# A change to a kernel

A Trainium2 kernel in raw Bass. Each change is traced through the code before it is run; then its result is given, and at the end why.

## The inputs

From the reference program:

~~~python
D_MODEL = 2048
BATCH = 1
SEQ = 256
DEPTH = 1
HEAD_DIM = 128
N_HEAD_SLOTS = 8
DILATED_GROUPS = ((128, 1), (512, 4), (2048, 16))
N_GROUPS = len(DILATED_GROUPS)
ATTN_WIDTH = N_HEAD_SLOTS * HEAD_DIM
POOL_WINDOWS = (2, 4, 8, 16)
N_POOL_GROUPS = len(POOL_WINDOWS)
POOL_WIDTH = D_MODEL // 2
POOL_GROUP = POOL_WIDTH // N_POOL_GROUPS
N_BRANCHES = 2
SPLIT_SIZES = (N_GROUPS * ATTN_WIDTH,
               N_GROUPS * ATTN_WIDTH,
               N_GROUPS * ATTN_WIDTH,
               ATTN_WIDTH,
               POOL_WIDTH,
               POOL_WIDTH,
               N_BRANCHES * D_MODEL)
IN_WIDTH = sum(SPLIT_SIZES)
DEEPNORM_ALPHA = (2.0 * DEPTH) ** 0.25
DEEPNORM_BETA = (8.0 * DEPTH) ** -0.25
LN_EPS = 1e-5
NEG_INF = -1e30
kernel_name = "hybrid_dilated_attn_pool_gated_deepnorm"
_drawn_inputs = setup_inputs
def setup_inputs(seed: int = 0) -> dict:
    key = jax.random.key(seed)
    ks = jax.random.split(key, 11)
    f32 = jnp.float32
    x = jax.random.normal(ks[0], (BATCH, SEQ, D_MODEL), f32)
    w_in = jax.random.normal(ks[1], (DEPTH, D_MODEL, IN_WIDTH), f32) * D_MODEL ** -0.5
    b_gate = jax.random.normal(ks[2], (DEPTH, N_BRANCHES * D_MODEL), f32) * 0.02
    w_pool = jax.random.normal(ks[3], (DEPTH, N_POOL_GROUPS, POOL_GROUP, POOL_GROUP), f32) * POOL_GROUP ** -0.5
    pool_scale = 1.0 + 0.02 * jax.random.normal(ks[4], (DEPTH, POOL_WIDTH), f32)
    w_proj_attn = jax.random.normal(ks[5], (DEPTH, ATTN_WIDTH, D_MODEL), f32) * ATTN_WIDTH ** -0.5 * DEEPNORM_BETA
    w_proj_pool = jax.random.normal(ks[6], (DEPTH, POOL_WIDTH, D_MODEL), f32) * POOL_WIDTH ** -0.5 * DEEPNORM_BETA
    w_out = jax.random.normal(ks[7], (DEPTH, D_MODEL, D_MODEL), f32) * D_MODEL ** -0.5 * DEEPNORM_BETA
    ln_gamma = 1.0 + 0.02 * jax.random.normal(ks[8], (DEPTH, D_MODEL), f32)
    ln_beta = 0.02 * jax.random.normal(ks[9], (DEPTH, D_MODEL), f32)
    return {"x": x, "w_in": w_in, "b_gate": b_gate, "w_pool": w_pool, "pool_scale": pool_scale,
            "w_proj_attn": w_proj_attn, "w_proj_pool": w_proj_pool, "w_out": w_out,
            "ln_gamma": ln_gamma, "ln_beta": ln_beta}
def setup_inputs(seed=0):
    import zlib
    import numpy as np
    out = dict(_drawn_inputs(seed))
    spreads = {}
    factors = {'b_gate': 8.0,
     'pool_scale': 8.0,
     'w_proj_attn': 3.109,
     'ln_gamma': 2.862,
     'ln_beta': 2.783}
    for name, (base, spread) in spreads.items():
        noise = np.random.default_rng([zlib.crc32(name.encode()), seed]).standard_normal(out[name].shape)
        drawn = base * np.exp(spread * noise) if base else spread * noise
        out[name] = __import__('jax').numpy.asarray(drawn.astype(out[name].dtype))
    for name, factor in factors.items():
        out[name] = (out[name] * factor).astype(out[name].dtype)
    return out
~~~

## The kernel

This version passes the check below. Parts that the changes do not touch are left out, as marked.

~~~python
from contextlib import ExitStack
import numpy as np
import concourse.bass as bass
from concourse import mybir
F32 = mybir.dt.float32
F32R = mybir.dt.float32r
ALU = mybir.AluOpType
ACT = mybir.ActivationFunctionType
P = 128
SEQ = 256
D_MODEL = 2048
HEADS = 8
HEAD_DIM = 128
DILATED = ((128, 1), (512, 4), (2048, 16))
GROUPS = len(DILATED)
POOL_WINDOWS = (2, 4, 8, 16)
POOL_GROUP = 256
POOL_WIDTH = D_MODEL // 2
POOL_TILES = POOL_WIDTH // P
POOL_STEPS = 4
POOL_COEFS = POOL_STEPS + 1
LN_EPS = 1e-5
ALPHA = 2.0 ** 0.25
SCALE = HEAD_DIM ** -0.5
NEG_INF = -1e30
TT = SEQ // P
KT = D_MODEL // P
OT = D_MODEL // P
HALF = KT // 2
CHUNK = KT * P
RING = 3
AHEAD = 2
WARM_UP = 17
A_STEPS, A_CHUNKS = HEADS, 12
B_STEPS, B_CHUNKS = 4, 12
A_BANKED = A_CHUNKS - GROUPS - 1
POOL_MAP = A_STEPS * A_CHUNKS
B_FIRST = POOL_MAP + 1
C_FIRST = B_FIRST + B_STEPS * B_CHUNKS
CHUNKS = C_FIRST + OT
BLOCK = 512
ROWS = 5
BLOCKS = D_MODEL // BLOCK
BLOCK_CHUNKS = OT // BLOCKS
BLOCK_KT = KT // BLOCK_CHUNKS
FROM = 1
V_FIRST, Z_ATTN, U_POOL, Z_POOL = 6, 9, 10, 11
SCORES_AFTER, SOFTMAX_SUM, PT_AFTER, PT_SPLIT = 6, 7, 8, 9
assert V_FIRST % RING == 0 and GROUPS == RING
S0 = GROUPS * P
THIRD = 512 + GROUPS * SEQ
S1 = GROUPS * SEQ
PTW = SEQ + P
PAD = 16
def banked(j):
    return j - min(max(j - V_FIRST, 0), GROUPS) - int(j > U_POOL)
def layer_kernel(nc, xt_d, x_d, stream_d, bias_d, scale_d, gamma_d, rows_d, row_kind_d, ident_d, mask_d,
                 coef_d, inv_d, out_d):
    with ExitStack() as ctx:
        def sem(name):
            return ctx.enter_context(nc.semaphore(name))
        def psum(name, shape):
            return ctx.enter_context(nc.psum_tensor(name, shape, F32))
        arena = ctx.enter_context(nc.sbuf_tensor("arena", [P, 206 * 256], F32))
# ... lines 65 to 67 left out
        def place(at, items):
            made = []
            for name, shape, dt in items:
                made.append(nc.alloc_sbuf_tensor_at(name, [P] + shape, dt, offset=at))
                at += 4 * int(np.prod(shape))
            return at, made
# ... lines 74 to 105 left out
        _, (xt_raw,) = place(at_phase, [("xt_raw", [KT, SEQ], F32)])
        _, (zeros,) = place(at_ya, [("zeros", [512], F32R)])
        end_b, (yp, merged) = place(at_phase, [
            ("yp", [POOL_TILES, 2, SEQ], F32R), ("merged", [OT, 2, SEQ], F32R)])
        _, (yp_f,) = place(end_b - 2 * 2 * SEQ * 4, [("yp_f", [2, 2 * SEQ], F32)])
        _, (res,) = place(at_p, [("res", [TT, D_MODEL], F32)])
        _, (gamma, rows) = place(at_ya, [("gamma", [D_MODEL], F32), ("rows", [D_MODEL], F32)])
        _, (rows_hi, rows_signed) = place(at_phase, [
            ("rows_hi", [D_MODEL], F32), ("rows_signed", [D_MODEL], F32)])
        _, (shift_rows, row_parts) = place(at_szp, [
            ("shift_rows", [TT, P], F32R), ("row_parts", [D_MODEL], F32R)])
        assert max(end_a, end_b) <= nc.sbuf_usable_end, (end_a, end_b, nc.sbuf_usable_end)
        proj_ps = psum("proj_ps", [P, 2, 512])
# ... lines 119 to 123 left out
        def block_sum(c, t):
            return (value_ps, mixed_ps)[t] if c % 2 == 0 else attn_ps[:, (2 + t) * 512:(3 + t) * 512]
        def norm_shift(t, c):
            if t == 0:
                return attn_ps[:, c * 512:(c + 1) * 512] if c < 2 else proj_ps[:, c - 2, :]
            return block_sum(c // 2, c % 2)
        x_landed = [sem(f"x_landed{q}") for q in range(4)]
        consts_landed = sem("consts_landed")
        tail_landed = sem("tail_landed")
        first_half_landed = [sem(f"first_half_landed{n}") for n in range(2)]
        raw_landed = [sem(f"raw_landed{s}") for s in range(RING)]
        zeros_ready = sem("zeros_ready")
        x_hi_done = sem("x_hi_done")
        x_lo_done = sem("x_lo_done")
        hi_split = sem("hi_split")
        lo_split = sem("lo_split")
        chunk_done = sem("chunk_done")
        act_evac = sem("act_evac")
# ... lines 142 to 176 left out
        N_CONSTS = 6
        CONSTS = 16 * N_CONSTS
        block = ctx.enter_context(nc.Block())
        def landed(eng, n, j, i, per):
            eng.wait_ge(raw_landed[(n + j) % RING], 16 * ((n + j) // RING + 1) + i * (16 * per // RING))
        @block.sync
        def _(sp):
            def load(slot, chunk):
                sp.dma_start(w_raw[:, slot, :], stream_d[chunk, :, :]).then_inc(raw_landed[slot], 16)
            def load_x(q):
                sp.dma_start(xt_raw[:, 4 * q:4 * q + 4, :], xt_d[q, :, :, :]).then_inc(x_landed[q], 16)
            def load_half(n, half):
                cols = slice(half * HALF * P, (half + 1) * HALF * P)
                sp.dma_start(w_raw[:, n, cols], stream_d[n, :, cols]).then_inc(
                    (first_half_landed[n], raw_landed[n])[half], 16)
            load_x(0)
            load_half(0, 0)
            load_x(1)
            load_half(0, 1)
            load_x(2)
            load_x(3)
            load_half(1, 0)
            load_half(1, 1)
            load(2, 2)
            for dst, src in ((ident[:, :], ident_d), (coef[:, :], coef_d), (gate_bias[:, :], bias_d),
                             (pool_scale[:, :], scale_d), (mask[:, :], mask_d), (inv[:, :, :], inv_d)):
                sp.dma_start(dst, src).then_inc(consts_landed, 16)
            whole = (CHUNKS - RING) // RING
            with sp.Fori(0, whole) as i:
                for j in range(RING):
                    sp.wait_ge(lo_split, i * (2 * RING) + 2 * (j + 1))
                    sp.dma_start(w_raw[:, j, :],
                                 stream_d[bass.ds(i * RING + (RING + j), 1), :, :]
                                 .rearrange("a p n -> (a p) n")).then_inc(raw_landed[j], 16)
            for n in range(RING * (whole + 1), CHUNKS):
                sp.wait_ge(lo_split, 2 * (n - RING + 1))
                load(n % RING, n)
            for n in range(TT * BLOCKS):
                sp.wait_ge(out_ready, n + 1)
                t, cols = n // BLOCKS, slice(n % BLOCKS * BLOCK, (n % BLOCKS + 1) * BLOCK)
                sp.dma_start(out_d[t, :, cols], res[:, t, cols]).then_inc(out_landed, 16)
            sp.wait_ge(out_landed, 16 * TT * BLOCKS)
        @block.tensor
        def _(pe):
            mm, turn = nc.tensor.matmul, nc.tensor.transpose
            ring_hi = w_hi[:, :, :].rearrange("p r c -> p (r c)")
            ring_lo = w_lo[:, :, :].rearrange("p r c -> p (r c)")
            def product(out, a_hi, a_lo, b_hi, b_lo, first=True, last=True):
                mm(out, a_hi, b_hi, start=first, stop=False)
                mm(out, a_hi, b_lo, start=False, stop=False)
                return mm(out, a_lo, b_hi, start=False, stop=last)
            def chunk(n, j, i, per, moving, between=None):
                slot = (n + j) % RING
                for half in range(2):
                    pe.wait_ge(lo_split, 2 * (n + j) + half + 1 + i * (2 * per))
                    for k in range(half * HALF, (half + 1) * HALF):
                        if between:
                            between(k)
                        bank, tile, first, last = moving(k)
                        cols = slice(k * P, (k + 1) * P)
                        done = product(bank, w_hi[:, slot, cols], w_lo[:, slot, cols],
                                       tile[:, 0, :], tile[:, 1, :], first, last)
                done.then_inc(chunk_done, 1)
            def next_bank(j, i):
                pe.wait_ge(proj_free, FROM + banked(j) + i * A_BANKED)
                if j == Z_POOL:
                    pe.wait_ge(u_copied, i + 1)
            def from_x(bank):
                return lambda k: (proj_ps[:, bank, 0:SEQ], xt[:, k, :, :], k == 0, k == KT - 1)
            def x_arrives(k):
                if k % 4 == 0:
                    pe.wait_ge(x_lo_done, k // 4 + 1)
            def scores(i):
                pe.wait_ge(proj_free, FROM + V_FIRST + i * A_BANKED)
                pe.wait_ge(pt_split, FROM + i * GROUPS)
                q = slice(0, P)
                for g in range(GROUPS):
                    out = (attn_ps[:, 0:512] if g < 2 else attn_ps[:, THIRD:THIRD + 2 * P]).rearrange(
                        "p (a c) -> p a c", a=2)
                    cols = slice(g * P, (g + 1) * P) if g < 2 else q
                    mm(out[:, :, cols], q_hi[:, g, q], keys[:, g, :, 0:P], start=True, stop=False)
                    mm(out[:, 1, cols], q_lo[:, g, q], keys[:, g, 0, 0:P], start=False, stop=True)
                q = slice(P, SEQ)
                for g in range(GROUPS):
                    at = 512 + g * SEQ
                    done = product(attn_ps[:, at:at + SEQ], q_hi[:, g, q], q_lo[:, g, q],
                                   keys[:, g, 0, :], keys[:, g, 1, :])
                done.then_inc(scores_ready, 1)
            def turn_probs(i):
                pe.wait_ge(consts_landed, CONSTS)
                pe.wait_ge(probs_ready, i * 2 + 2)
                for g in range(GROUPS):
                    at = g * 512
                    turn(attn_ps[:, at:at + P], s_sb[:, g * P:(g + 1) * P], ident[:, :])
                    for kt in range(2):
                        src = S0 + g * SEQ + kt * P
                        done = turn(attn_ps[:, at + P + kt * P:at + 2 * P + kt * P],
                                    s_sb[:, src:src + P], ident[:, :])
                    done.then_inc(pt_ready, 1)
            def values(j, i):
                n = V_FIRST + j
                pe.wait_ge(lo_split, 2 * n + 2 + i * (2 * A_CHUNKS))
                if j == 0:
                    pe.wait_ge(v_split, FROM + i * TT)
                before, upto = j * KT // GROUPS, (j + 1) * KT // GROUPS
                for k in range(before, upto):
                    cols = slice(k * GROUPS * P, (k + 1) * GROUPS * P)
                    for t in range(TT):
                        tokens = slice(t * P, (t + 1) * P)
                        done = product(v_ps[t][:, :], xt[:, k, 0, tokens], xt[:, k, 1, tokens],
                                       ring_hi[:, cols], ring_lo[:, cols], k == 0, k == KT - 1)
                    if j > 0 and k == before:
                        done.then_inc(chunk_done, 1)
                if j == GROUPS - 1:
                    done.then_inc(chunk_done, 1)
            def mix(i):
                pe.wait_ge(pt_split, FROM + i * GROUPS + GROUPS)
                pe.wait_ge(v_split, FROM + i * TT + TT)
                pe.wait_ge(mixed_free, FROM + i)
                for g in range(GROUPS):
                    v = slice(g * P, (g + 1) * P)
                    for kt in range(TT):
                        queries, cols = ((slice(0, SEQ), slice(0, SEQ)), (slice(P, SEQ), slice(SEQ, PTW)))[kt]
                        done = product(mixed_ps[:, queries], v_hi[:, kt, v], v_lo[:, kt, v],
                                       pt[:, g, 0, cols], pt[:, g, 1, cols],
                                       g == 0 and kt == 0, g == GROUPS - 1 and kt == TT - 1)
                done.then_inc(mixed_ready, 1)
            pe.wait_ge(zeros_ready, 1)
            for _ in range(WARM_UP):
                mm(mixed_ps[:, :], zeros[:, 0:P], zeros[:, :], start=True, stop=True)
            pe.sem_inc(chunk_done, FROM)
            with pe.Fori(0, A_STEPS) as i:
                for j in range(A_CHUNKS):
                    if V_FIRST <= j < V_FIRST + GROUPS:
                        values(j - V_FIRST, i)
                    else:
                        chunk(0, j, i, A_CHUNKS, from_x(j % 2), x_arrives if j == 0 else None)
                    next_bank(j, i)
                    if j == SCORES_AFTER:
                        scores(i)
                    if j == PT_AFTER:
                        turn_probs(i)
                mix(i)
            pe.wait_ge(lo_split, 2 * POOL_MAP + 2)
            pe.wait_ge(pool_split, POOL_TILES)
            slot = POOL_MAP % RING
            for g in range(POOL_TILES // 2):
                for m in range(2):
                    for kk in range(2):
                        cols = slice((g * 2 + kk) * POOL_GROUP + m * P, (g * 2 + kk) * POOL_GROUP + (m + 1) * P)
                        last = product(attn_ps[:, g * 512 + m * SEQ:g * 512 + (m + 1) * SEQ],
                                       w_hi[:, slot, cols], w_lo[:, slot, cols],
                                       p_hi[:, 2 * g + kk, :], p_lo[:, 2 * g + kk, :],
                                       first=(kk == 0), last=(kk == 1))
                last.then_inc(pool_ready if g < POOL_TILES // 2 - 1 else chunk_done, 1)
            pe.wait_ge(proj_free, FROM + A_STEPS * A_BANKED)
            def from_y(k):
                bank, kk = k // HALF, k % HALF
                return (proj_pair[:, bank, :], (ya, yp)[bank][:, kk, :, :],
                        kk == 0, kk == HALF - 1)
            with pe.Fori(0, B_STEPS) as i:
                for j in range(B_CHUNKS):
                    d, z = j // 3, j % 3
                    if z < 2:
                        pe.wait_ge(tanh_done, 2 * A_STEPS + 2 * (d - 1) + z + 1 + i * (2 * B_STEPS))
                        chunk(B_FIRST, j, i, B_CHUNKS, from_x(z))
                    else:
# ... lines 344 to 347 left out
            def out_products(n, kk, t):
                c, k = (n - C_FIRST) // BLOCK_CHUNKS, (n - C_FIRST) % BLOCK_CHUNKS * BLOCK_KT + kk
                cols, tokens = slice(kk * BLOCK, (kk + 1) * BLOCK), slice(t * P, (t + 1) * P)
                if k == 0 and c >= 2:
                    pe.wait_ge(rows_added, TT * (c - 2) + t + 1)
                return product(block_sum(c, t)[:, :], merged[:, k, 0, tokens], merged[:, k, 1, tokens],
                               w_hi[:, n % RING, cols], w_lo[:, n % RING, cols], k == 0, k == KT - 1)
# ... lines 355 to 365 left out
            for t in range(TT):
                for kk in range(BLOCK_KT):
                    done = out_products(CHUNKS - 1, kk, t)
                done.then_inc((first_rows_done, chunk_done)[t], 1)
            def turn_row(t):
                pe.wait_ge(shift_ready, t + 1)
                turn((value_ps, mixed_ps)[t][0:ROWS, 0:P], shift_parts[:, t, 0:ROWS],
                     ident[:, :]).then_inc(row_turned, 1)
            def shift_product(t, c):
                mm(norm_shift(t, c)[:, :], shift_rows[0:ROWS, t, :], row_parts[0:ROWS, c * BLOCK:(c + 1) * BLOCK],
                   start=True, stop=True).then_inc(norm_shift_ready, 1)
            turn_row(0)
            pe.wait_ge(rows_split, 1)
# ... lines 379 to 386 left out
        @block.scalar
        def _(act):
            activation = nc.scalar.activation
            def hi_part(slot, half):
                cols = slice(half * HALF * P, (half + 1) * HALF * P)
                activation(w_hi[:, slot, cols], w_raw[:, slot, cols], ACT.Copy).then_inc(hi_split, 1)
            def split_hi(n, j, i, per):
                landed(act, n, j, i, per)
                if n or j >= RING or per:
                    act.wait_ge(chunk_done, FROM + n + j - AHEAD + i * per)
                for half in range(2):
                    hi_part((n + j) % RING, half)
            def projected(n, j, i, per):
                act.wait_ge(chunk_done, FROM + n + j + 1 + i * per)
            for q in range(4):
                act.wait_ge(x_landed[q], 16)
                activation(xt[:, 4 * q:4 * q + 4, 0, :], xt_raw[:, 4 * q:4 * q + 4, :],
                           ACT.Copy).then_inc(x_hi_done, 1)
                if q < 2:
                    act.wait_ge((first_half_landed[0], raw_landed[0])[q], 16)
                    hi_part(0, q)
            for half in range(2):
                act.wait_ge((first_half_landed[1], raw_landed[1])[half], 16)
                hi_part(1, half)
            def exp_probs(i):
                act.wait_ge(max_ready, i + 1)
                for t, cols in ((0, slice(0, S0)), (1, slice(S0, S0 + S1))):
                    activation(s_sb[:, cols], s_sb[:, cols], ACT.Exp, bias=nmax[:, t:t + 1], scale=SCALE,
                               accum_out=den[:, t:t + 1]).then_inc(exp_done, 1)
            def v_hi_parts(i):
                act.wait_ge(chunk_done, FROM + V_FIRST + GROUPS + i * A_CHUNKS)
                for t in range(TT):
                    activation(v_hi[:, t, :], v_ps[t][:, :], ACT.Copy).then_inc(v_hi_done, 1)
            with act.Fori(0, A_STEPS) as i:
                for j in range(A_CHUNKS):
                    if j == SOFTMAX_SUM:
                        exp_probs(i)
                    if j == PT_SPLIT:
                        for g in range(GROUPS):
                            act.wait_ge(pt_ready, i * GROUPS + g + 1)
                            activation(pt[:, g, 0, :], attn_ps[:, g * 512:g * 512 + PTW],
                                       ACT.Copy).then_inc(pt_hi_done, 1)
                    split_hi(0, j + AHEAD, i, A_CHUNKS)
                    if j == V_FIRST + GROUPS - 1:
                        v_hi_parts(i)
                    if j < V_FIRST:
                        projected(0, j, i, A_CHUNKS)
                        activation((q_hi[:, j // 2, :], keys[:, j // 2, 0, :])[j % 2],
                                   proj_ps[:, j % 2, 0:SEQ], ACT.Copy).then_inc(act_evac, 1)
                    if j in (Z_ATTN, Z_POOL):
                        projected(0, j, i, A_CHUNKS)
                        activation(th_gate[:, int(j == Z_POOL), :], proj_ps[:, j % 2, 0:SEQ], ACT.Tanh,
                                   scale=0.5).then_inc(tanh_done, 1)
                    if j == U_POOL:
                        projected(0, j, i, A_CHUNKS)
                        activation(u_pad[:, PAD:PAD + SEQ], proj_ps[:, j % 2, 0:SEQ],
                                   ACT.Copy).then_inc(u_copied, 1)
            split_hi(POOL_MAP, AHEAD, 0, 0)
            act.wait_ge(chunk_done, FROM + POOL_MAP + 1)
            act.dma_start(res[:, :, :], x_d).then_inc(tail_landed, 16)
            for g in range(POOL_TILES // 2):
                act.wait_ge(yp_f_ready, 2 * g + 2)
                activation(yp[:, 2 * g:2 * g + 2, 0, :],
                           yp_f[:, g % 2, :].rearrange("p (m s) -> p m s", m=2), ACT.Copy).then_inc(yp_hi_done, 1)
            act.wait_ge(bias_ready, 1)
            with act.Fori(0, B_STEPS) as i:
                for j in range(B_CHUNKS):
                    split_hi(B_FIRST, j + AHEAD, i, B_CHUNKS)
                    if j % 3 < 2:
                        projected(B_FIRST, j, i, B_CHUNKS)
                        act.wait_ge(pair_free, FROM + j // 3 + i * B_STEPS)
                        activation(th_gate[:, j % 3, :], proj_ps[:, j % 3, 0:SEQ], ACT.Tanh,
                                   bias=half_bias[:, bass.ds(i * 4 + ((j % 3) * OT + j // 3), 1)],
                                   scale=0.5).then_inc(tanh_done, 1)
            act.wait_ge(chunk_done, FROM + C_FIRST)
            act.dma_start(gamma[:, :], gamma_d).then_inc(tail_landed, 16)
            act.dma_start(rows[0:ROWS, :], rows_d).then_inc(tail_landed, 16)
            act.dma_start(row_kind[0:ROWS, 0:2], row_kind_d).then_inc(tail_landed, 16)
            whole = (OT - AHEAD) // RING
            with act.Fori(0, whole) as i:
# ... lines 467 to 478 left out
        def _(dve):
# ... lines 480 to 483 left out
                def ready(self):
                    dve.wait_ge(vec, self.count + (self.i * self.per if self.per else 0))
                def add(self, ins):
                    ins.then_inc(vec, 1)
                    self.count += 1
                def link(self, ins):
                    self.add(ins)
                    self.ready()
            chain = Chain()
            for counted in (proj_free, pt_split, v_split, mixed_free, pair_free):
                dve.sem_inc(counted, FROM)
            def lo_part(slot, half):
                cols = slice(half * HALF * P, (half + 1) * HALF * P)
                tt(w_lo[:, slot, cols], w_raw[:, slot, cols], w_hi[:, slot, cols].bitcast(F32),
                   ALU.subtract).then_inc(lo_split, 1)
            def split_lo(n, j, i, per):
                slot = (n + j) % RING
                for half in range(2):
                    dve.wait_ge(hi_split, 2 * (n + j) + half + 1 + i * (2 * per))
                    lo_part(slot, half)
            def freed(j, i):
                dve.wait_ge(proj_free, FROM + banked(j) + 1 + i * A_BANKED)
            def silu_doubled(dst, z, j, i):
                dve.wait_ge(tanh_done, z + 1 + i * 2)
                stt(out=dst, in0=th_gate[:, z, :], scalar=1.0, in1=proj_ps[:, j % 2, 0:SEQ],
                    op0=ALU.add, op1=ALU.mult).then_inc(proj_free, 1)
            nc.vector.memset(zeros[:, :].bitcast(F32), 0.0).then_inc(zeros_ready, 1)
            for q in range(4):
                dve.wait_ge(x_hi_done, q + 1)
                tt(xt[:, 4 * q:4 * q + 4, 1, :], xt_raw[:, 4 * q:4 * q + 4, :],
                   xt[:, 4 * q:4 * q + 4, 0, :].bitcast(F32), ALU.subtract).then_inc(x_lo_done, 1)
                if q < 2:
                    dve.wait_ge(hi_split, q + 1)
                    lo_part(0, q)
            split_lo(0, 1, 0, 0)
            for pad in (u_pad, pool_a, pool_b):
                chain.add(nc.vector.memset(pad[:, 0:PAD], 0.0))
            chain.ready()
            def masked_max(i):
# ... lines 523 to 533 left out
                chain.link(tt(smax[:, 0:1], smax[:, 0:1], smax[:, 2:3], ALU.max))
                ts(nmax[:, 0:2], smax[:, 0:2], -SCALE, None, ALU.mult).then_inc(max_ready, 1)
            def normalise(i):
                dve.wait_ge(exp_done, i * 2 + 2)
                chain.link(nc.vector.reciprocal(rden[:, 0:2], den[:, 0:2]))
                for t, cols in ((0, slice(0, S0)), (1, slice(S0, S0 + S1))):
                    ts(s_sb[:, cols], s_sb[:, cols], rden[:, t:t + 1], None, ALU.mult).then_inc(probs_ready, 1)
            def pool(h):
                src = u_pad
                for k, dst in enumerate((pool_a, pool_b, pool_a, pool_b)):
                    back = PAD - 2 ** k
                    chain.link(stt(out=dst[:, PAD:PAD + SEQ], in0=src[:, back:back + SEQ],
                                   scalar=coef[:, bass.ds(h * POOL_COEFS + k, 1)],
                                   in1=src[:, PAD:PAD + SEQ], op0=ALU.mult, op1=ALU.add))
                    src = dst
                chain.link(tt(pool_a[:, PAD:2 * PAD], src[:, PAD:2 * PAD], tile_of(inv, h), ALU.mult))
                chain.add(tt(sum_f[:, 0:PAD], pool_a[:, PAD:2 * PAD], u_pad[:, PAD:2 * PAD], ALU.subtract))
                chain.link(stt(out=sum_f[:, PAD:SEQ], in0=src[:, 2 * PAD:PAD + SEQ],
                               scalar=coef[:, bass.ds(h * POOL_COEFS + POOL_STEPS, 1)],
                               in1=u_pad[:, 2 * PAD:PAD + SEQ], op0=ALU.mult, op1=ALU.subtract))
                chain.link(copy(tile_of(p_hi, h), sum_f[:, :]))
                tt(tile_of(p_lo, h), sum_f[:, :], tile_of(p_hi, h).bitcast(F32), ALU.subtract).then_inc(pool_split, 1)
            def tile_of(t, tile):
                return t[:, bass.ds(tile, 1), :].rearrange("p a s -> p (a s)")
            def split(src, parts, tile, signal):
                both = parts[:, bass.ds(tile, 1), :, :].rearrange("p a b s -> p (a b) s")
                chain.link(copy(both[:, 0, :], src))
                tt(both[:, 1, :], src, both[:, 0, :].bitcast(F32), ALU.subtract).then_inc(signal, 1)
            per_a = 17
            start_a = chain.count
            with dve.Fori(0, A_STEPS) as i:
                chain.i, chain.per = i, per_a
                for j in range(A_CHUNKS):
                    if j == SOFTMAX_SUM:
                        normalise(i)
                    if j == PT_SPLIT:
                        for g in range(GROUPS):
                            dve.wait_ge(pt_hi_done, i * GROUPS + g + 1)
                            tt(pt[:, g, 1, :], attn_ps[:, g * 512:g * 512 + PTW],
                               pt[:, g, 0, :].bitcast(F32), ALU.subtract).then_inc(pt_split, 1)
                    if j == Z_POOL:
                        dve.wait_ge(u_copied, i + 1)
                        pool(i)
                    split_lo(0, j + AHEAD, i, A_CHUNKS)
                    if j < V_FIRST:
                        g = j // 2
                        hi, lo = ((q_hi[:, g, :], q_lo[:, g, :]), (keys[:, g, 0, :], keys[:, g, 1, :]))[j % 2]
                        dve.wait_ge(act_evac, j + 1 + i * (2 * GROUPS))
                        tt(lo, proj_ps[:, j % 2, 0:SEQ], hi.bitcast(F32), ALU.subtract).then_inc(proj_free, 1)
                    if j == SCORES_AFTER:
                        masked_max(i)
                    if j == Z_ATTN:
                        silu_doubled(silu_za[:, :], 0, j, i)
                    if j == V_FIRST + GROUPS - 1:
                        for t in range(TT):
                            dve.wait_ge(v_hi_done, i * TT + t + 1)
                            tt(v_lo[:, t, :], v_ps[t][:, :], v_hi[:, t, :].bitcast(F32),
                               ALU.subtract).then_inc(v_split, 1)
                    if j == Z_POOL:
                        silu_doubled(tile_of(szp, i), 1, j, i)
# ... lines 594 to 596 left out
                    op0=ALU.mult, op1=ALU.mult).then_inc(mixed_free, 1)
                dve.wait_ge(mixed_free, FROM + i + 1)
                split(mixed_f[:, :], ya, i, y_split)
            assert chain.count - start_a == per_a, chain.count - start_a
            chain.count, chain.per = start_a + per_a * A_STEPS, 0
            split_lo(POOL_MAP, AHEAD, 0, 0)
            ts(half_bias[:, :], gate_bias[:, :], 0.5, None, ALU.mult).then_inc(bias_ready, 1)
            chain.link(ts(half_scale[:, :], pool_scale[:, :], 0.5, None, ALU.mult))
            dve.wait_ge(proj_free, FROM + A_STEPS * A_BANKED)
            for g in range(POOL_TILES // 2):
                if g < POOL_TILES // 2 - 1:
                    dve.wait_ge(pool_ready, g + 1)
                else:
                    dve.wait_ge(chunk_done, FROM + POOL_MAP + 1)
                if g >= 2:
                    dve.wait_ge(yp_split, g - 1)
# ... lines 613 to 642 left out
            def add_rows(c, t):
                at = res[:, t, c * BLOCK:(c + 1) * BLOCK]
                stt(out=at, in0=at, scalar=ALPHA, in1=block_sum(c, t)[:, :],
                    op0=ALU.mult, op1=ALU.add).then_inc(rows_added, 1)
            def statistics(c, t):
                dve.wait_ge(rows_added, TT * c + t + 1)
                chain.add(nc.vector.bn_stats(stats[:, t, c, :], res[:, t, c * BLOCK:(c + 1) * BLOCK]))
            def times_gamma(c, t):
                at = res[:, t, c * BLOCK:(c + 1) * BLOCK]
                chain.add(tt(at, at, gamma[:, c * BLOCK:(c + 1) * BLOCK], ALU.mult))
            def variance(t):
                chain.ready()
                chain.link(nc.vector.bn_aggr(mv[:, t, 0:2], stats[:, t, :, :].rearrange("p a s -> p (a s)")))
                ts(mv[:, t, 2:3], mv[:, t, 1:2], LN_EPS, None, ALU.add).then_inc(var_ready, 1)
            def token_rstd(t):
                dve.wait_ge(std_ready, t + 1)
                chain.add(nc.vector.reciprocal(rstd[:, 2 + t:3 + t], rstd[:, t:t + 1]))
            def token_shift(t):
                chain.ready()
                for out in (shift[:, t:t + 1], shift_parts[:, t, 0:1].bitcast(F32R),
                            shift_parts[:, t, 1:2].bitcast(F32R)):
                    chain.add(stt(out=out, in0=mv[:, t, 0:1], scalar=-1.0, in1=rstd[:, 2 + t:3 + t],
                                  op0=ALU.mult, op1=ALU.mult))
            def token_shift_lo(t):
                chain.ready()
                tt(shift_parts[:, t, 2:3].bitcast(F32R), shift[:, t:t + 1], shift_parts[:, t, 0:1],
                   ALU.subtract).then_inc(shift_ready, 1)
            def normalise_rows(t, c):
                dve.wait_ge(norm_shift_ready, t * BLOCKS + c + 1)
                at = res[:, t, c * BLOCK:(c + 1) * BLOCK]
                stt(out=at, in0=at, scalar=rstd[:, 2 + t:3 + t], in1=norm_shift(t, c)[:, :],
                    op0=ALU.mult, op1=ALU.add).then_inc(out_ready, 1)
# ... lines 675 to 715 left out
def _mask():
    t, s = np.arange(SEQ)[:, None], np.arange(SEQ)[None, :]
    tiles = []
    for tile in range(TT):
        for window, dilation in DILATED:
            sees = (s <= t) & (t - s <= window) & ((t - s) % dilation == 0)
            m = np.where(sees, 0.0, NEG_INF).astype(np.float32)
            tiles.append(m[tile * P:(tile + 1) * P, :(tile + 1) * P])
    return np.ascontiguousarray(np.concatenate(tiles, axis=1))
def _pool_tables():
    coef = np.zeros((POOL_TILES, POOL_COEFS), np.float32)
    inv = np.zeros((POOL_TILES, PAD), np.float32)
    for tile in range(POOL_TILES):
        w = POOL_WINDOWS[tile * P // POOL_GROUP]
        coef[tile, :int(np.log2(w))] = 1.0
        coef[tile, POOL_STEPS] = 1.0 / w
        inv[tile] = 1.0 / np.minimum(np.arange(1, PAD + 1), w).astype(np.float32)
    return (np.ascontiguousarray(np.broadcast_to(coef.reshape(1, -1), (P, POOL_TILES * POOL_COEFS))),
            np.ascontiguousarray(np.broadcast_to(inv.reshape(1, POOL_TILES, PAD), (P, POOL_TILES, PAD))))
def _tiles(w):
    k, n = w.shape
    return w.reshape(k // P, P, n // P, P).transpose(2, 1, 0, 3)
def _stream(w_in, w_pool, w_proj_attn, w_proj_pool, w_out):
    cols = _tiles(w_in)
    qkv = GROUPS * HEADS
    z_attn, u_pool, z_pool = 3 * qkv, 3 * qkv + HEADS, 3 * qkv + HEADS + POOL_TILES
    gates = z_pool + POOL_TILES
    stream = np.empty((CHUNKS, P, CHUNK), np.float32)
    n = 0
    for h in range(HEADS):
        order = [part * qkv + g * HEADS + h for g in range(GROUPS) for part in range(2)]
        order += [None] * GROUPS + [z_attn + h, u_pool + h, z_pool + h]
        for j, tile in enumerate(order):
            if tile is not None:
                stream[n + j] = cols[tile].reshape(P, CHUNK)
        values = cols[2 * qkv + h:3 * qkv:HEADS].transpose(1, 2, 0, 3).reshape(P, GROUPS, CHUNK)
        stream[n + V_FIRST:n + V_FIRST + GROUPS] = values.transpose(1, 0, 2)
        n += A_CHUNKS
    stream[n] = w_pool.reshape(4, 2, P, POOL_GROUP).transpose(2, 0, 1, 3).reshape(P, CHUNK)
    n += 1
    attn, pool = _tiles(w_proj_attn), _tiles(w_proj_pool)
    last = w_out.reshape(BLOCK_CHUNKS, BLOCK_KT, P, BLOCKS, BLOCK).transpose(3, 0, 2, 1, 4)
    for d in range(OT):
        stream[n] = cols[gates + d].reshape(P, CHUNK)
        stream[n + 1] = cols[gates + OT + d].reshape(P, CHUNK)
        stream[n + 2] = np.concatenate([attn[d], pool[d]], axis=1).reshape(P, CHUNK)
        n += 3
    stream[n:] = last.reshape(OT, P, CHUNK)
    return stream
def kernel(x, w_in, b_gate, w_pool, pool_scale, w_proj_attn, w_proj_pool, w_out, ln_gamma, ln_beta):
# ... lines 766 to 770 left out
                                   ln_gamma, ln_beta))
    coef, inv = _pool_tables()
    arrays = {
        "xt": x.T.reshape(4, 4, P, SEQ).transpose(0, 2, 1, 3),
        "x_rows": x.reshape(TT, P, D_MODEL).transpose(1, 0, 2),
        "weights": _stream(w_in, w_pool, w_proj_attn, w_proj_pool, w_out),
        "gate_bias": b_gate.reshape(2 * OT, P).T,
# ... lines 778 to 788 left out
    args = [nc.dram_tensor(k, v.shape, mybir.dt.from_np(v.dtype), kind="ExternalInput").ap()
            for k, v in arrays.items()]
    args.append(nc.dram_tensor("out_rows", (TT, P, D_MODEL), F32, kind="ExternalOutput").ap())
# ... lines 792 to 795 left out
~~~

## The check

Each version is built for the chip and then run in the instruction-level simulator with its race detector on. The run must end, and the outputs must be finite and agree with the reference within bounds. A version can fail by a data race, a semaphore race, a deadlock, NaN or inf, wrong values, a read of memory that it has not written, or a refusal by the build. The simulator fills memory that was never written with NaN and refuses most reads of bytes that still belong to an earlier tile.

## Change 1, to the kernel above

~~~diff
--- before.py
+++ after.py
@@ -30,7 +30,8 @@
 CHUNK = KT * P
 RING = 3
 AHEAD = 2
-WARM_UP = 17
+WARM_UP = 10
+PIECES = ((0, 2), (2, 4), (4, 8), (8, 12), (12, 16))
 A_STEPS, A_CHUNKS = HEADS, 12
 B_STEPS, B_CHUNKS = 4, 12
 A_BANKED = A_CHUNKS - GROUPS - 1
@@ -127,10 +128,13 @@
             if t == 0:
                 return attn_ps[:, c * 512:(c + 1) * 512] if c < 2 else proj_ps[:, c - 2, :]
             return block_sum(c // 2, c % 2)
-        x_landed = [sem(f"x_landed{q}") for q in range(4)]
+        x_landed = [sem(f"x_landed{q}") for q in range(len(PIECES))]
         consts_landed = sem("consts_landed")
         tail_landed = sem("tail_landed")
-        first_half_landed = [sem(f"first_half_landed{n}") for n in range(2)]
+        piece_landed = [[sem(f"piece_landed{n}_{q}") for q in range(len(PIECES) - 1)] for n in range(2)]
+        half_landed = sem("half_landed")
+        piece_hi_done = sem("piece_hi_done")
+        piece_lo_done = sem("piece_lo_done")
         raw_landed = [sem(f"raw_landed{s}") for s in range(RING)]
         zeros_ready = sem("zeros_ready")
         x_hi_done = sem("x_hi_done")
@@ -177,6 +181,11 @@
         N_CONSTS = 6
         CONSTS = 16 * N_CONSTS
         block = ctx.enter_context(nc.Block())
+        LAST = len(PIECES) - 1
+        def piece_cols(q):
+            return slice(PIECES[q][0] * P, PIECES[q][1] * P)
+        def piece_arrival(n, q):
+            return raw_landed[n] if q == LAST else piece_landed[n][q]
         def landed(eng, n, j, i, per):
             eng.wait_ge(raw_landed[(n + j) % RING], 16 * ((n + j) // RING + 1) + i * (16 * per // RING))
         @block.sync
@@ -184,25 +193,32 @@
             def load(slot, chunk):
                 sp.dma_start(w_raw[:, slot, :], stream_d[chunk, :, :]).then_inc(raw_landed[slot], 16)
             def load_x(q):
-                sp.dma_start(xt_raw[:, 4 * q:4 * q + 4, :], xt_d[q, :, :, :]).then_inc(x_landed[q], 16)
-            def load_half(n, half):
+                k = slice(*PIECES[q])
+                sp.dma_start(xt_raw[:, k, :], xt_d[:, k, :]).then_inc(x_landed[q], 16)
+            def load_piece(n, q):
+                sp.dma_start(w_raw[:, n, piece_cols(q)], stream_d[n, :, piece_cols(q)]).then_inc(
+                    piece_arrival(n, q), 16)
+            load_x(0)
+            load_x(1)
+            load_piece(0, 1)
+            load_piece(1, 1)
+            for q in range(2, len(PIECES)):
+                load_x(q)
+                load_piece(0, q)
+                load_piece(1, q)
+            for half, signal in enumerate((half_landed, raw_landed[2])):
                 cols = slice(half * HALF * P, (half + 1) * HALF * P)
-                sp.dma_start(w_raw[:, n, cols], stream_d[n, :, cols]).then_inc(
-                    (first_half_landed[n], raw_landed[n])[half], 16)
-            load_x(0)
-            load_half(0, 0)
-            load_x(1)
-            load_half(0, 1)
-            load_x(2)
-            load_x(3)
-            load_half(1, 0)
-            load_half(1, 1)
-            load(2, 2)
+                sp.dma_start(w_raw[:, 2, cols], stream_d[2, :, cols]).then_inc(signal, 16)
+            sp.wait_ge(lo_split, 2)
+            load(0, RING)
             for dst, src in ((ident[:, :], ident_d), (coef[:, :], coef_d), (gate_bias[:, :], bias_d),
                              (pool_scale[:, :], scale_d), (mask[:, :], mask_d), (inv[:, :, :], inv_d)):
                 sp.dma_start(dst, src).then_inc(consts_landed, 16)
+            for j in range(1, RING):
+                sp.wait_ge(lo_split, 2 * (j + 1))
+                load(j, RING + j)
             whole = (CHUNKS - RING) // RING
-            with sp.Fori(0, whole) as i:
+            with sp.Fori(1, whole) as i:
                 for j in range(RING):
                     sp.wait_ge(lo_split, i * (2 * RING) + 2 * (j + 1))
                     sp.dma_start(w_raw[:, j, :],
@@ -225,17 +241,17 @@
                 mm(out, a_hi, b_hi, start=first, stop=False)
                 mm(out, a_hi, b_lo, start=False, stop=False)
                 return mm(out, a_lo, b_hi, start=False, stop=last)
-            def chunk(n, j, i, per, moving, between=None):
+            def k_tile(bank, tile, slot, k, first, last):
+                cols = slice(k * P, (k + 1) * P)
+                return product(bank, w_hi[:, slot, cols], w_lo[:, slot, cols],
+                               tile[:, 0, :], tile[:, 1, :], first, last)
+            def chunk(n, j, i, per, moving):
                 slot = (n + j) % RING
                 for half in range(2):
                     pe.wait_ge(lo_split, 2 * (n + j) + half + 1 + i * (2 * per))
                     for k in range(half * HALF, (half + 1) * HALF):
-                        if between:
-                            between(k)
                         bank, tile, first, last = moving(k)
-                        cols = slice(k * P, (k + 1) * P)
-                        done = product(bank, w_hi[:, slot, cols], w_lo[:, slot, cols],
-                                       tile[:, 0, :], tile[:, 1, :], first, last)
+                        done = k_tile(bank, tile, slot, k, first, last)
                 done.then_inc(chunk_done, 1)
             def next_bank(j, i):
                 pe.wait_ge(proj_free, FROM + banked(j) + i * A_BANKED)
@@ -243,9 +259,19 @@
                     pe.wait_ge(u_copied, i + 1)
             def from_x(bank):
                 return lambda k: (proj_ps[:, bank, 0:SEQ], xt[:, k, :, :], k == 0, k == KT - 1)
-            def x_arrives(k):
-                if k % 4 == 0:
-                    pe.wait_ge(x_lo_done, k // 4 + 1)
+            def first_chunks():
+                for q, (before, upto) in enumerate(PIECES):
+                    pe.wait_ge(x_lo_done, q + 1)
+                    for n in range(2):
+                        if q == LAST:
+                            pe.wait_ge(lo_split, 2 * n + 2)
+                        else:
+                            pe.wait_ge(piece_lo_done, 2 * q + n + 1)
+                        for k in range(before, upto):
+                            bank, tile, first, last = from_x(n)(k)
+                            done = k_tile(bank, tile, n, k, first, last)
+                        if q == LAST:
+                            done.then_inc(chunk_done, 1)
             def scores(i):
                 pe.wait_ge(proj_free, FROM + V_FIRST + i * A_BANKED)
                 pe.wait_ge(pt_split, FROM + i * GROUPS)
@@ -305,18 +331,25 @@
             for _ in range(WARM_UP):
                 mm(mixed_ps[:, :], zeros[:, 0:P], zeros[:, :], start=True, stop=True)
             pe.sem_inc(chunk_done, FROM)
-            with pe.Fori(0, A_STEPS) as i:
+            def head(i, first):
                 for j in range(A_CHUNKS):
+                    if first and j < 2:
+                        if j == 0:
+                            first_chunks()
+                        continue
                     if V_FIRST <= j < V_FIRST + GROUPS:
                         values(j - V_FIRST, i)
                     else:
-                        chunk(0, j, i, A_CHUNKS, from_x(j % 2), x_arrives if j == 0 else None)
+                        chunk(0, j, i, A_CHUNKS, from_x(j % 2))
                     next_bank(j, i)
                     if j == SCORES_AFTER:
                         scores(i)
                     if j == PT_AFTER:
                         turn_probs(i)
                 mix(i)
+            head(0, True)
+            with pe.Fori(1, A_STEPS) as i:
+                head(i, False)
             pe.wait_ge(lo_split, 2 * POOL_MAP + 2)
             pe.wait_ge(pool_split, POOL_TILES)
             slot = POOL_MAP % RING
@@ -387,6 +420,9 @@
         @block.scalar
         def _(act):
             activation = nc.scalar.activation
+            for n in range(2):
+                act.dma_start(w_raw[:, n, piece_cols(0)], stream_d[n, :, piece_cols(0)]).then_inc(
+                    piece_landed[n][0], 16)
             def hi_part(slot, half):
                 cols = slice(half * HALF * P, (half + 1) * HALF * P)
                 activation(w_hi[:, slot, cols], w_raw[:, slot, cols], ACT.Copy).then_inc(hi_split, 1)
@@ -398,16 +434,19 @@
                     hi_part((n + j) % RING, half)
             def projected(n, j, i, per):
                 act.wait_ge(chunk_done, FROM + n + j + 1 + i * per)
-            for q in range(4):
+            for q, (before, upto) in enumerate(PIECES):
                 act.wait_ge(x_landed[q], 16)
-                activation(xt[:, 4 * q:4 * q + 4, 0, :], xt_raw[:, 4 * q:4 * q + 4, :],
-                           ACT.Copy).then_inc(x_hi_done, 1)
-                if q < 2:
-                    act.wait_ge((first_half_landed[0], raw_landed[0])[q], 16)
-                    hi_part(0, q)
-            for half in range(2):
-                act.wait_ge((first_half_landed[1], raw_landed[1])[half], 16)
-                hi_part(1, half)
+                activation(xt[:, before:upto, 0, :], xt_raw[:, before:upto, :], ACT.Copy).then_inc(x_hi_done, 1)
+                for n in range(2):
+                    act.wait_ge(piece_arrival(n, q), 16)
+                    hi = activation(w_hi[:, n, piece_cols(q)], w_raw[:, n, piece_cols(q)], ACT.Copy)
+                    if q == LAST:
+                        hi.then_inc(hi_split, 2)
+                    else:
+                        hi.then_inc(piece_hi_done, 1)
+            for half, arrival in enumerate((half_landed, raw_landed[2])):
+                act.wait_ge(arrival, 16)
+                hi_part(2, half)
             def exp_probs(i):
                 act.wait_ge(max_ready, i + 1)
                 for t, cols in ((0, slice(0, S0)), (1, slice(S0, S0 + S1))):
@@ -417,7 +456,7 @@
                 act.wait_ge(chunk_done, FROM + V_FIRST + GROUPS + i * A_CHUNKS)
                 for t in range(TT):
                     activation(v_hi[:, t, :], v_ps[t][:, :], ACT.Copy).then_inc(v_hi_done, 1)
-            with act.Fori(0, A_STEPS) as i:
+            def head(i, first):
                 for j in range(A_CHUNKS):
                     if j == SOFTMAX_SUM:
                         exp_probs(i)
@@ -426,7 +465,8 @@
                             act.wait_ge(pt_ready, i * GROUPS + g + 1)
                             activation(pt[:, g, 0, :], attn_ps[:, g * 512:g * 512 + PTW],
                                        ACT.Copy).then_inc(pt_hi_done, 1)
-                    split_hi(0, j + AHEAD, i, A_CHUNKS)
+                    if not first or j > 0:
+                        split_hi(0, j + AHEAD, i, A_CHUNKS)
                     if j == V_FIRST + GROUPS - 1:
                         v_hi_parts(i)
                     if j < V_FIRST:
@@ -441,6 +481,9 @@
                         projected(0, j, i, A_CHUNKS)
                         activation(u_pad[:, PAD:PAD + SEQ], proj_ps[:, j % 2, 0:SEQ],
                                    ACT.Copy).then_inc(u_copied, 1)
+            head(0, True)
+            with act.Fori(1, A_STEPS) as i:
+                head(i, False)
             split_hi(POOL_MAP, AHEAD, 0, 0)
             act.wait_ge(chunk_done, FROM + POOL_MAP + 1)
             act.dma_start(res[:, :, :], x_d).then_inc(tail_landed, 16)
@@ -508,14 +551,22 @@
                 stt(out=dst, in0=th_gate[:, z, :], scalar=1.0, in1=proj_ps[:, j % 2, 0:SEQ],
                     op0=ALU.add, op1=ALU.mult).then_inc(proj_free, 1)
             nc.vector.memset(zeros[:, :].bitcast(F32), 0.0).then_inc(zeros_ready, 1)
-            for q in range(4):
+            for q, (before, upto) in enumerate(PIECES):
                 dve.wait_ge(x_hi_done, q + 1)
-                tt(xt[:, 4 * q:4 * q + 4, 1, :], xt_raw[:, 4 * q:4 * q + 4, :],
-                   xt[:, 4 * q:4 * q + 4, 0, :].bitcast(F32), ALU.subtract).then_inc(x_lo_done, 1)
-                if q < 2:
-                    dve.wait_ge(hi_split, q + 1)
-                    lo_part(0, q)
-            split_lo(0, 1, 0, 0)
+                tt(xt[:, before:upto, 1, :], xt_raw[:, before:upto, :], xt[:, before:upto, 0, :].bitcast(F32),
+                   ALU.subtract).then_inc(x_lo_done, 1)
+                for n in range(2):
+                    if q == LAST:
+                        dve.wait_ge(hi_split, 2 * n + 2)
+                    else:
+                        dve.wait_ge(piece_hi_done, 2 * q + n + 1)
+                    lo = tt(w_lo[:, n, piece_cols(q)], w_raw[:, n, piece_cols(q)],
+                            w_hi[:, n, piece_cols(q)].bitcast(F32), ALU.subtract)
+                    if q == LAST:
+                        lo.then_inc(lo_split, 2)
+                    else:
+                        lo.then_inc(piece_lo_done, 1)
+            split_lo(0, 2, 0, 0)
             for pad in (u_pad, pool_a, pool_b):
                 chain.add(nc.vector.memset(pad[:, 0:PAD], 0.0))
             chain.ready()
@@ -561,8 +612,7 @@
                 tt(both[:, 1, :], src, both[:, 0, :].bitcast(F32), ALU.subtract).then_inc(signal, 1)
             per_a = 17
             start_a = chain.count
-            with dve.Fori(0, A_STEPS) as i:
-                chain.i, chain.per = i, per_a
+            def head(i, first):
                 for j in range(A_CHUNKS):
                     if j == SOFTMAX_SUM:
                         normalise(i)
@@ -574,7 +624,8 @@
                     if j == Z_POOL:
                         dve.wait_ge(u_copied, i + 1)
                         pool(i)
-                    split_lo(0, j + AHEAD, i, A_CHUNKS)
+                    if not first or j > 0:
+                        split_lo(0, j + AHEAD, i, A_CHUNKS)
                     if j < V_FIRST:
                         g = j // 2
                         hi, lo = ((q_hi[:, g, :], q_lo[:, g, :]), (keys[:, g, 0, :], keys[:, g, 1, :]))[j % 2]
@@ -597,6 +648,12 @@
                     op0=ALU.mult, op1=ALU.mult).then_inc(mixed_free, 1)
                 dve.wait_ge(mixed_free, FROM + i + 1)
                 split(mixed_f[:, :], ya, i, y_split)
+            head(0, True)
+            assert chain.count - start_a == per_a, chain.count - start_a
+            chain.count, chain.per = start_a, per_a
+            with dve.Fori(1, A_STEPS) as i:
+                chain.i = i
+                head(i, False)
             assert chain.count - start_a == per_a, chain.count - start_a
             chain.count, chain.per = start_a + per_a * A_STEPS, 0
             split_lo(POOL_MAP, AHEAD, 0, 0)
@@ -771,7 +828,7 @@
                                    ln_gamma, ln_beta))
     coef, inv = _pool_tables()
     arrays = {
-        "xt": x.T.reshape(4, 4, P, SEQ).transpose(0, 2, 1, 3),
+        "xt": x.T.reshape(KT, P, SEQ).transpose(1, 0, 2),
         "x_rows": x.reshape(TT, P, D_MODEL).transpose(1, 0, 2),
         "weights": _stream(w_in, w_pool, w_proj_attn, w_proj_pool, w_out),
         "gate_bias": b_gate.reshape(2 * OT, P).T,
~~~

### Trace

1. Hunks, in order.
- Constants: `WARM_UP` 17 to 10, and `PIECES` of k ranges 0-2, 2-4, 4-8, 8-12, 12-16.
- Semaphores: five `x_landed`, `piece_landed[2][4]`, `half_landed`, `piece_hi_done`, `piece_lo_done`; `first_half_landed` goes. Helpers `piece_cols` and `piece_arrival` are added.
- SP: x and chunks 0/1 load by piece, chunk 2 by halves; chunks 3, 4, 5 are peeled; the loop becomes `Fori(1, whole)`.
- PE: `k_tile` and `first_chunks` appear, `x_arrives` goes, and `head(0, True)` is peeled with `continue` for j 0 and 1.
- ACT: two DMAs of piece 0, hi splits by piece, chunk 2 hi before the head, peeled head.
- DVE: the same for lo splits, peeled head, chain counters reset.
- Host: `xt` becomes [P, KT, SEQ].

2. Do the loads cover everything? x pieces 0 to 4 are loaded by SP. Chunk pieces 1 to 4 come from SP, and piece 0 of chunks 0 and 1 from ACT. Chunk 2 comes in halves, columns 0-1023 and 1024-2047. The host layout `x.T.reshape(KT, P, SEQ).transpose(1, 0, 2)` indexes [p, k, s], and `xt_d[:, k, :]` matches `xt_raw[:, k, :]`. Sources and shapes agree.

3. Can the slot refills overtake readers? Chunk 3 goes to slot 0 after `lo_split` reaches 2. That increment is the last lo piece of chunk 0, `lo.then_inc(lo_split, 2)`. DVE waited `piece_hi_done` and `hi_split` before each piece, and ACT waited each arrival, so the old DMA writes and ACT reads are behind it. Earlier lo pieces sit ahead on the DVE queue, which the Trainium skill's TensorE page describes as strict FIFO. Chunks 4 and 5 wait for 4 and 6. In the loop, i = 1, j = 0 waits for 8 and loads chunk 6, so no chunk is skipped or repeated.

4. Arrival counts. `raw_landed[0]` gets 16 from the last piece of chunk 0, then 32 from chunk 3. `landed` for chunk 3 asks 16 * (3 // 3 + 1) = 32. The chunk 3 DMA is issued only after ACT has passed the 16, so the two DMAs never share the count in flight. `raw_landed[2]` gets 16 from the second half of chunk 2 only, and `half_landed` covers the other. Chunk 5 asks 32. These agree.

5. Split counts. `piece_hi_done` and `piece_lo_done` reach 2q + n + 1, at most 8. `hi_split` goes 2, 4 at the last pieces, then 5, 6 for chunk 2; DVE waits 2, 4, 5, 6. `lo_split` follows the same way. Chunk 3 then waits `hi_split` 7 and 8. An increment of 2 from a compute instruction is unusual: the skill's overview says compute semaphores increment by 1. Whether the builder refuses a larger amount is not settled by that line, and `sem_inc(chunk_done, FROM)` uses only 1. This remains a small risk.

6. `w_hi` and `w_lo` reuse. ACT in the first head skips j = 0; at j = 1 it splits chunk 3 after `chunk_done` reaches FROM + 3 - 2 = FROM + 1, meaning chunk 0 is consumed. DVE overwrites `w_lo` slot 0 only after hi part 7. Slot 0 is protected, and later trips use the old formula.

7. `first_chunks` itself. For q = 0 PE waits `x_lo_done` 1, then `piece_lo_done` 1 and 2. For q = 3 it waits 7 and 8. For q = 4 it waits `lo_split` 2 and 4. The accumulation groups are open together in `proj_ps[:, 0, 0:SEQ]` and `proj_ps[:, 1, 0:SEQ]`. The shape [P, 2, 512] of fp32 gives each index 2 KiB, a bank. The skill's PSUM page says a start clears bits only in its own bank, so k == 0 of chunk 1 does not disturb chunk 0. `chunk_done` goes to 2, then 3, with FROM = 1.

8. Which waits left with the peeled j? Before, each j ran `chunk(...)` and then `next_bank(j, i)`. That call waits `proj_free` for FROM + banked(j) + i * A_BANKED, with A_BANKED = 12 - 3 - 1 = 8.
- j = 0: waits for 1, already given by `dve.sem_inc(counted, FROM)`. It lets chunk 1 use bank 1.
- j = 1: waits for 2, which is the evacuation of chunk 0 from bank 0. It lets chunk 2 use bank 0.
In the peeled head both j = 0 and j = 1 hit `continue` before `next_bank`. The wait for 2 is gone. The wait for 1 was redundant.

9. Does anything else hold chunk 2 back? PE goes from the last matmul of `first_chunks` to j = 2, `chunk(0, 2, 0, 12, from_x(0))`. Its first wait is `lo_split` for 2 * 2 + 0 + 1 = 5. The producer is `split_lo(0, 2, 0, 0)`, which DVE runs before the pad memsets and before `head(0, True)`. DVE reads bank 0 only inside that head, after `act_evac` 1, through `tt(lo, proj_ps[:, j % 2, 0:SEQ], ...)`, whose completion is the `proj_free` increment to 2. So `lo_split` 5 precedes the DVE read and says nothing about it.

10. And ACT? It runs `hi_part(2, 0)` and `hi_part(2, 1)`, then `head(0, True)`, where `projected(0, 0, ...)` waits `chunk_done` 2 and reads `proj_ps[:, 0, 0:SEQ]` into `q_hi`. `hi_split` 5 comes before this read on ACT's queue. The second half of chunk 2 needs `lo_split` 6, which also precedes both reads. PE can therefore issue `start=True` into bank 0, then all of chunk 2, with the ACT copy and the DVE subtraction of chunk 0 unordered against it.

11. Is the bank truly shared? j = 2 gives 2 % 2 = 0 and chunk 0 used n = 0: same bank, same columns 0-255, all partitions. The skill's PSUM page says a TensorE write and a ScalarE or VectorE read on one bank and quadrant at once raise a collision. After j = 2, `next_bank(2, 0)` waits for 3, which covers bank 1 before chunk 3, so only chunk 2 is exposed.

12. Remaining places. The DVE chain: the first head adds 17, the count returns to `start_a` with per 17, and trips 1 to 7 wait start_a + 17 i, which matches. The initial state of `Chain` is partly left out; its `ready` handles per = 0. SP waits before loading the constants, but the first splits need none of them, so no cycle forms. With `WARM_UP` 10 the warm-up still ends on PE before `mix`. Lines of `masked_max` are left out and untouched.

13. Weighing. The increments of 2 are only a possible refusal. The missing `proj_free` wait is certain from the printed lines: chunk 2's matmuls into `proj_ps` bank 0 are unordered with the ACT and DVE reads of chunk 0. Wrong queries could follow, but a race detector should meet the unordered accesses first. The forecast is a data race on PSUM in the first head.

Verdict before the run: it fails with a data race (chance of passing: 4 in 100).

### Result

The version failed with a data race.

~~~text
PsumBankConflict: PSUM bank conflict (core 0): PE WRITE(proj_ps) and the earlier Activation READ(proj_ps) both use PSUM bank 0, partitions 0-31, and nothing orders them: the earlier instruction is Activation instruction #20 and engine PE is only synchronized with Activation instructions through #18.
Prior Instruction I-2758 : ACT Activation wait:S[chunk_done]>=2 out=[dt.float32r@q_hi_77_set:[[768, 128], [1, 256]]] in=[dt.float32@proj_ps_set:[[1024, 128], [1, 256]], 0, 1, 0] func=ActivationFunctionType.Copy  update:S[act_evac]++1
Current Instruction I-320 :  PE Matmult wait:S[lo_split]>=5 out=[dt.float32@proj_ps_set:[[1024, 128], [1, 256]]] in=[dt.float32r@xt_49_set:[[8192, 128], [1, 256]], dt.float32r@w_hi_51_set+4096:[[6144, 128], [1, 128]]] start_tensor_calc=True stop_tensor_calc=False tile_size=(128, 128) tile_position=(0, 0) 
~~~

## Trying a fix

Step 8 found it. I-320 is PE's first matmul of chunk 2, waiting only `lo_split` >= 5; I-2758 is ACT's `q_hi` read of bank 0, waiting `chunk_done` >= 2. The added `continue` skipped `next_bank(1, 0)`; both peeled chunks must reach that call.

~~~diff
--- before.py
+++ after.py
@@ -337,6 +337,5 @@
                         if j == 0:
                             first_chunks()
-                        continue
-                    if V_FIRST <= j < V_FIRST + GROUPS:
+                    elif V_FIRST <= j < V_FIRST + GROUPS:
                         values(j - V_FIRST, i)
                     else:
~~~

PE now waits for `proj_free` 2 before chunk 2. DVE raises it after subtracting chunk 0, having waited for ACT's `act_evac` 1, so both reads are ordered. ACT and DVE need only `chunk_done` 2 for this, already given, so no cycle forms. `lo_split` reached 5 in the failed run, so increments of 2 were accepted. A later hidden fault is the main risk, chiefly in left-out lines. Chance of passing: 90 in 100.

The patched version passed the check.

The run confirms that `next_bank` after the peeled chunks cures the fault in the simulator; the patched version was not run on a chip. It gives up the overlap of chunk 2 with chunk 0's evacuation and keeps the pieces. The cause's "both peeled chunks must reach that call" is false: chunk 1's call suffices. The forecast's "need only `chunk_done` 2" omits the chunk 2 splits that come earlier on both queues; these wait for no matmul, so it still holds that no cycle forms.

## Why change 1 failed

The Trainium skill's PSUM page has the deciding rule: a TensorE write and a ScalarE or VectorE read on one bank and quadrant at once raise `PSUM_COLLISION` and return wrong data. Before the change, `next_bank` ran after every j and held chunk 2 behind the ACT and DVE reads of chunk 0. On a chip the results can be wrong when the accesses overlap, and chunk 2 may overwrite chunk 0 before it is copied; not run.

The trace in hindsight. The forecast was right, and by the real cause. Step 8 decided it, and steps 9 to 11 showed that no other wait covered the readers of the shared bank. One clause of step 10 is false: `lo_split` 6 precedes DVE's read, but nothing orders it before ACT's read, which follows only `hi_split` 6 and `chunk_done` 2. The conclusion of step 10 holds, because `lo_split` 6 does not wait for either read. The doubt in step 5 about `then_inc(lo_split, 2)` and `then_inc(hi_split, 2)` is settled for the build and simulator: the patched version keeps both lines. The chain reset and the SP order of step 12 also stand in the patched version. Step 12 rested partly on the left-out start of `Chain`, a remark that the verdict did not need.

To carry over. When the first trips of a loop are peeled and skipped with `continue`, list every wait that is skipped, and check that the accesses which it ordered are still ordered by another: here, the next write to a reused PSUM bank behind that bank's ScalarE and VectorE readers.
